# A change to a kernel

A Trainium2 kernel in raw Bass. Each change is traced through the code before it is run; then its result is given, and at the end why.

## The inputs

From the reference program:

~~~python
D_MODEL = 1024
BATCH = 1
SEQ = 512
DEPTH = 2
N_EVEN = (DEPTH + 1) // 2
N_ODD = DEPTH // 2
GDN_HEAD_DIM = 128
GDN_WIDTH = D_MODEL // 2
GDN_HEADS = GDN_WIDTH // GDN_HEAD_DIM
CONV_K = 4
CHUNK = 64
S5_WIDTH = D_MODEL - GDN_WIDTH
S5_GROUP = 16
S5_GROUPS = S5_WIDTH // S5_GROUP
S5_STATE = 64
SB_HEAD_DIM = 128
SB_HEADS = D_MODEL // SB_HEAD_DIM
QBLOCK = 128
FFN_HIDDEN = -(-8 * D_MODEL // (3 * 256)) * 256
EVEN_IN = 4 * GDN_WIDTH + 2 * GDN_HEADS + S5_WIDTH
NORM_EPS = 1e-6
kernel_name = "hybrid_gdn_s5_stickbreak_adaln"
~~~

The reference program's inputs, by name, type and shape:

~~~text
x: float32 [1, 512, 1024]
c: float32 [1, 1024]
ada_w: float32 [2, 1024, 6144]
ada_b: float32 [2, 6144]
norm_mix_w: float32 [2, 1024]
norm_ffn_w: float32 [2, 1024]
ffn_w_in: float32 [2, 1024, 5632]
ffn_w_out: float32 [2, 2816, 1024]
hy_w_in: float32 [1, 1024, 2568]
hy_conv_w: float32 [1, 4, 1536]
hy_a_log: float32 [1, 4]
hy_dt_bias: float32 [1, 4]
hy_head_norm_w: float32 [1, 128]
s5_lam_re: float32 [1, 32, 64]
s5_lam_im: float32 [1, 32, 64]
s5_log_dt: float32 [1, 32]
s5_b_re: float32 [1, 32, 64, 16]
s5_b_im: float32 [1, 32, 64, 16]
s5_c_re: float32 [1, 32, 16, 64]
s5_c_im: float32 [1, 32, 16, 64]
s5_d: float32 [1, 512]
s5_glu_w: float32 [1, 512, 512]
s5_glu_b: float32 [1, 512]
hy_w_out: float32 [1, 1024, 1024]
sb_w_in: float32 [1, 1024, 3072]
sb_w_out: float32 [1, 1024, 1024]
final_norm_w: float32 [1024]
~~~

## The kernel

This version passes the check below. Parts that the changes do not touch are left out, as marked.

~~~python
from contextlib import ExitStack
import numpy as np
import concourse.bass as bass
from concourse import mybir
F32 = mybir.dt.float32
F32R = mybir.dt.float32r
I32 = mybir.dt.int32
ALU = mybir.AluOpType
ACT = mybir.ActivationFunctionType
AX = mybir.AxisListType
P = 128
T = 512
D = 1024
KT = D // P
TT = T // P
# ... lines 16 to 28 left out
B_SB = B_FF0 + FF_UNITS
# ... lines 30 to 50 left out
def trunk(nc, x, c, ada_w, ada_b, norm_mix_w, norm_ffn_w, ffn_w_in, ffn_w_out, hy_w_in, hy_conv_w,
# ... lines 52 to 55 left out
    with ctx:
        base = -(-nc.sbuf_base // 64) * 64
        def at(name, offset, shape, dt=F32):
            return nc.alloc_sbuf_tensor_at(name, shape, dt, offset=base + round(offset * KB))
# ... lines 60 to 65 left out
        ff_hi = at("ff_hi", 96, [P, 12, T], F32R)
        ff_lo = at("ff_lo", 120, [P, 12, T], F32R)
        ada1_in = [at(f"ada1_in{s}", 144 + 12 * s, [P, 3072]) for s in range(2)]
        ada1_acc = at("ada1_acc", 168, [P, 3072])
        x_tok = at("x_tok", 64, [P, TT, D])
        lam = at("lam", 154, [16, 32, P])
        ada_first = [at(f"ada_first{g}", o, [P, 4, D]) for g, o in enumerate((96, 120, 138))]
# ... lines 73 to 114 left out
        o_n, o_z = gdn("o_n", 72), at("o_z", 80, [P, NH, T])
        mo_hi, mo_lo = at("mo_hi", 96, [P, NH, T], F32R), at("mo_lo", 112, [P, NH, T], F32R)
        sb_qk = at("sb_qk", 144, [P, 2, 4, T])
        sb_v = at("sb_v", 160, [P, TT, 4, P])
        zb = [at("zb0", 168, [P, 1280]), at("zb1", 136, [P, 1280])]
        e_b = at("e_b", 173, [P, 1280])
        sp_hi, sp_lo = at("sp_hi", 178, [P, 1280], F32R), at("sp_lo", 183, [P, 1280], F32R)
        w_b = at("w_b", 112, [P, 1280])
        ones_r, tril_r = at("ones_r", 117, [P, P], F32R), at("tril_r", 117.5, [P, P], F32R)
        ident_r, below_r = at("ident_r", 118, [P, P], F32R), at("below_r", 118.5, [P, P], F32R)
        out_tok = at("out_tok", 96, [P, TT, D])
        cursor = [190.0]
        def small(name, shape, dt=F32):
            t = at(name, cursor[0], shape, dt)
            cursor[0] += -(-int(np.prod(shape[1:])) // 8) * 8 * 4 / KB
            return t
        ident, ones, triu, tril, below = (small(n, [P, P])
                                          for n in ("ident", "ones", "triu", "tril", "below"))
        bd16 = small("bd16", [P, P])
        level = [small(f"level{i}", [P, P]) for i in range(3)]
        tmp = [small(f"tmp{i}", [P, T]) for i in range(2)]
        S = at("S", 194.5, [P, NH, P])
# ... lines 137 to 143 stand in the diff
        mod = small("mod", [P, 96])
        c_col, c_act = small("c_col", [P, 8]), small("c_act", [P, 8])
        n_scale = small("n_scale", [P, KT])
        cst = small("cst", [P, 2])
        ss, rstd = small("ss", [P, TT]), small("rstd", [P, TT])
        ba = small("ba", [P, TT, 8])
        beta, g_log, gc, gc_exp, k_fac, s_fac = (small(n, [P, TT, NH]) for n in (
            "beta", "g_log", "gc", "gc_exp", "k_fac", "s_fac"))
        g_t = [at(f"g_t{i}", 177.5 + 0.0625 * i, [P, TT, NH]) for i in range(2)]
        neg_a, dt_b = small("neg_a", [P, NH]), small("dt_b", [P, NH])
        qk_ss, qk_rn = small("qk_ss", [P, 2, NH, TT]), small("qk_rn", [P, 2, NH, TT])
        o_ss, o_rn = small("o_ss", [P, NH, TT]), small("o_rn", [P, NH, TT])
        q_pw = small("q_pw", [P, 2, SC, PAIRS])
        g_tq = at("g_tq", 176.0, [P, 4, PAIRS])
        bb_t = at("bb_t", 175.0, [P, PAIRS, GH])
        tmp_o = [sq, diag[:, :, :].rearrange("p c i -> p (c i)")]
        assert base + cursor[0] * KB <= nc.sbuf_usable_end, cursor
        EPS_C, ONE_C = cst[:, 0:1], cst[:, 1:2]
        CONV, NMIX, NFFN, NFIN, S5D, GLUB, HNW = 0, 48, 64, 80, 88, 92, 96
        banks = ctx.enter_context(nc.psum_tensor("banks", [P, 8, T], F32))
        bank = [banks[:, i, :] for i in range(8)]
        flat = banks[:, :, :].rearrange("p b t -> p (b t)")
# ... lines 166 to 171 left out
        block_done, block_free = sem("block_done"), sem("block_free")
        x_in, vec_in, c_in, lam_in, bc_in, gdn_in = (sem(n) for n in (
# ... lines 174 to 176 left out
        vec_t, vec_ready, c_ready = sem("vectors_turned"), sem("vectors_ready"), sem("c_ready")
# ... lines 178 to 182 left out
        ada_used, mod_sum, mod_done = sem("ada_tiles_used"), sem("mod_summed"), sem("mod_ready")
        sq_done, sq_added, ss_done = sem("squares_ready"), sem("squares_added"), sem("mean_square_ready")
        sd_done, diag_done, rb_done = sem("norm_root_ready"), sem("norm_diag_ready"), sem("norm_rows_ready")
        h_scaled, hi_norm, hn_done = sem("h_scaled"), sem("hn_hi_done"), sem("hn_done")
        dve_step, act_step, pool_step = sem("dve_steps"), sem("act_steps"), sem("pool_steps")
        dt_done, lam_exp, lam_trig, lam_done = (sem(n) for n in (
# ... lines 189 to 241 left out
        def ada_steps(eng, layer, n_f, body):
            if layer == 0:
# ... lines 244 to 246 left out
                if n_f > 10:
                    body(5, False)
            else:
                with eng.Fori(0, n_f // 2) as i:
# ... lines 251 to 253 left out
        def _(sp):
# ... lines 255 to 259 left out
            def cols(wt, col, k=KT, width=256):
                def views(s):
                    half = k // 2
                    dst = raw[s][:, 0:k * width].rearrange("p (k m) -> p k m", k=k)
                    src = wt[:, bass.ds(col, width)].rearrange("(k p) m -> p k m", p=P)
                    return [(dst[:, 0:half, :], src[:, 0:half, :]), (dst[:, half:k, :], src[:, half:k, :])]
                return views
            def ada0_tile(part, t):
                n = 8 * part + t
                if n >= 18:
                    sp.wait_ge(ada_used, n - 1)
                src = ada_w[0].rearrange("(p t) n -> p t n", t=8)[:, t, part * D:(part + 1) * D]
                sp.dma_start(ada0_in[n % 2][:, :], src).then_inc(ada0_ld[n % 2], 16)
# ... lines 273 to 277 left out
            for g in range(4):
# ... lines 279 to 281 left out
                sp.dma_start(ada_first[g][:, :, :], rows[:, :, (g // 2) * D:(g // 2 + 1) * D])\
# ... lines 283 to 288 left out
            for t in range(4):
                sp.wait_ge(block_free, B_U + t + 1)
# ... lines 291 to 297 left out
            for t in range(8):
                ada0_tile(2, t)
# ... lines 300 to 303 left out
            for n in range(4, 8):
                load_slot(n, n % 2, cols(w, 256 * (n - 2))(n % 2))
                if n < 6:
                    for t in range(4):
                        ada0_tile(3, 4 * (n - 4) + t)
            for n in range(8, 10):
                for t in ((0, 1), (2, 3, 4, 5))[n - 8]:
                    ada0_tile(4, t)
                load_slot(n, n % 2, cols(w, 256 * (n - 2))(n % 2))
            for t in (6, 7):
                ada0_tile(4, t)
            for t in range(8):
                ada0_tile(5, t)
# ... lines 317 to 332 left out
            def ffn(layer, slot):
                first = 0
                for half, n_f in enumerate(HALVES):
# ... lines 336 to 343 left out
                    with sp.Fori(0, n_f // 2) as i:
                        in_slots(i)
                    slot += n_f
                    rows = ffn_w_out[layer][first * P:(first + n_f) * P, :]
                    with sp.Fori(0, 2) as i:
                        for s in range(4):
                            load_slot(slot + 4 * i + s, s % 2,
                                      cols(rows, 512 * i + 128 * s, k=n_f, width=P)(s % 2))
                    slot += 8
                    first += n_f
            ffn(0, 16)
            with sp.Fori(0, 2) as i:
                for pair in range(2):
                    for kind in range(3):
                        s = (3 * pair + kind) % 2
                        load_slot(54 + 6 * i + 3 * pair + kind, s,
                                  cols(sb_w_in[0], kind * D + 256 * pair + 512 * i)(s))
            with sp.Fori(0, 2) as i:
                for s in range(2):
                    load_slot(66 + 2 * i + s, s, cols(sb_w_out[0], 512 * i + 256 * s)(s))
            ffn(1, 70)
            for t in range(TT):
                sp.wait_ge(fin_copied, KT)
                sp.dma_start(out[0].rearrange("(t p) d -> p t d", p=P)[:, t, :],
                             out_tok[:, t, :]).then_inc(out_sem, 16)
            sp.wait_ge(out_sem, 16 * TT)
        @block.tensor
        def _(pe):
            def pass3(o, lh, ll, rh, rl, first, last):
# ... lines 373 to 383 stand in the diff
            def slot_ready(n):
                pe.wait_ge(lo_done, n + 1)
            def four_blocks(slot, unit, rhs_hi, rhs_lo, k_tiles=KT, drained_units=3, first=False):
                for s in range(2):
                    slot_ready(slot + s)
                    for j in range(2):
                        r = 2 * s + j
                        if not first:
                            pe.wait_ge(block_free, unit + r - 3)
                        gemm(unit + r, r, s, j, rhs_hi, rhs_lo, k_tiles)
            def norm(n):
                pe.wait_ge(sq_added, 8 * (n + 1))
                for c_ in range(TT):
                    last = pe.matmul(bank[6][:, c_:c_ + 1], sq_sum[:, c_ * P:(c_ + 1) * P],
                                     ones[:, 0:1], start=True, stop=True)
                last.then_inc(ss_done, 1)
                pe.wait_ge(diag_done, n + 1)
                pe.matmul(bank[6][:, :], ones[:, :], diag[:, :, :].rearrange("p c i -> p (c i)"),
                          start=True, stop=True).then_inc(rb_done, 1)
            def mod_parts(part, accs, n_used):
                for n, acc in enumerate(accs):
                    pe.wait_ge(ada_used, n_used[n])
                    for k in range(KT):
                        m = 8 * (part + n) + k
                        last = pe.matmul(bank[7][:, m:m + 1], acc[:, k * P:(k + 1) * P], ones[:, 0:1],
                                         start=True, stop=True)
                last.then_inc(mod_sum, 1)
            pe.wait_ge(consts, 1)
            pe.wait_ge(x_in, 16 * TT)
            for k in range(KT):
                b = k % 4
                if k >= 4:
                    pe.wait_ge(x_done, k - 3)
                for t in range(TT):
# ... lines 418 to 423 stand in the diff
            pe.wait_ge(bc_in, 16 * 8)
            for part in range(2):
                for q in range(4):
# ... lines 427 to 439 stand in the diff
            for k in range(KT):
                pe.wait_ge(hn_done, k + 1)
                last = pass3(bank[5][0:8, :], w_ba_hi[:, k, :], w_ba_lo[:, k, :], hn_hi[:, k, :],
                             hn_lo[:, k, :], k == 0, k == KT - 1)
            last.then_inc(ba_rows, 1)
            four_blocks(0, B_U, hn_hi, hn_lo, first=True)
            pe.wait_ge(ba_copied, 1)
            pe.wait_ge(mod_done, 1)
            for t in range(TT):
                last = pe.transpose(bank[7][:, 300 + 8 * t:308 + 8 * t], ba_row[:, t * P:(t + 1) * P],
                                    ident[0:8, 0:8])
            last.then_inc(ba_sum, 1)
            pe.wait_ge(wt_done, 2)
            for q in range(8):
                src = (wt_re, wt_im)[q // 4]
                b = 4 + q % 2
                if q >= 2:
                    pe.wait_ge(w_done, q - 1)
                for r in range(4):
                    i = 4 * (q % 4) + r
                    last = pe.transpose(bank[b][:, r * P:(r + 1) * P],
                                        src[:, i, :, :].rearrange("p j h -> p (j h)"), ident[:, :])
# ... lines 462 to 486 left out
            for part in range(2):
                for hb in range(2):
                    b = 4 + 2 * part + hb
                    for r in range(8):
                        for par in range(2):
                            i = 8 * hb + r
                            last = pe.matmul(bank[b][64 * par:64 * par + 64, r * NC:(r + 1) * NC],
                                             w_in[:, part, i, 64 * par:64 * par + 64],
# ... lines 495 to 562 left out
            four_blocks(10, B_GLU, ys_hi, ys_lo, k_tiles=4)
# ... lines 564 to 611 left out
            for c_ in range(TT):
                for hd in range(NH):
                    if c_ == 0:
# ... lines 615 to 618 left out
                        pe.wait_ge(block_free, B_OUT0)
# ... lines 620 to 642 left out
            with pe.Fori(0, 2) as i:
                for s in range(2):
# ... lines 645 to 647 left out
                    for j in range(2):
                        r = 2 * s + j
                        pe.wait_ge(block_free, B_OUT0 + 4 * i + r - 3)
                        for k in range(KT):
                            last = pass3(bank[r][:, :], mh[:, k, j * P:(j + 1) * P],
                                         ml[:, k, j * P:(j + 1) * P], mix_hi[k], mix_lo[k],
                                         k == 0, k == KT - 1)
                        last.then_inc(block_done, 1)
            norm(1)
            def ffn(layer, slot, unit, n):
                for half, n_f in enumerate(HALVES):
                    with pe.Fori(0, n_f // 2) as i:
                        for s in range(2):
                            slot_ready(slot + 2 * i + s)
                            for two in range(2):
                                r = 2 * s + two
                                pe.wait_ge(block_free, unit + 4 * i + r - 3)
                                mh = whi[s][:, :].rearrange("p (k two m) -> p k two m", k=KT, two=2)
                                ml = wlo[s][:, :].rearrange("p (k two m) -> p k two m", k=KT, two=2)
                                for k in range(KT):
                                    if r == 0:
                                        pe.wait_ge(hn_done, 8 * n + k + 1)
                                    last = pass3(bank[r][:, :], mh[:, k, two, :], ml[:, k, two, :],
                                                 hn_hi[:, k, :], hn_lo[:, k, :], k == 0, k == KT - 1)
                                last.then_inc(block_done, 1)
                    slot, unit = slot + n_f, unit + 2 * n_f
# ... lines 674 to 685 stand in the diff
            pe.wait_ge(cons_r, 1)
            def project(p_, m):
                kind, j = m // 2, m % 2
                s, unit = (p_ + kind) % 2, B_SB + 6 * p_ + m
                if j == 0:
                    slot_ready(54 + 3 * p_ + kind)
                pe.wait_ge(block_free, unit - 1)
                mh = whi[s][:, :].rearrange("p (k m) -> p k m", k=KT)
                ml = wlo[s][:, :].rearrange("p (k m) -> p k m", k=KT)
                if kind < 2:
                    for k in range(KT):
                        if p_ == 0 and m == 0:
                            pe.wait_ge(hn_done, 16 + k + 1)
                        last = pass3(bank[7 - j][:, :], mh[:, k, j * P:(j + 1) * P],
                                     ml[:, k, j * P:(j + 1) * P], hn_hi[:, k, :], hn_lo[:, k, :],
                                     k == 0, k == KT - 1)
                else:
                    for tt in range(2):
                        t0 = (2 * j + tt) * P
                        for k in range(KT):
                            last = pass3(bank[7 - j][:, tt * 256:(tt + 1) * 256],
                                         hn_hi[:, k, t0:t0 + P], hn_lo[:, k, t0:t0 + P],
# ... lines 708 to 711 left out
            def scores(hd):
                if hd % 2 == 0:
                    pe.wait_ge(block_free, B_SB + 3 * hd + 6)
# ... lines 715 to 747 left out
            def out_block(m, k0, k1, last_part=True):
                s, j = (m // 2) % 2, m % 2
                if k0 == 0:
                    if j == 0:
                        slot_ready(66 + m // 2)
                    pe.wait_ge(block_free, B_OUT1 + m - 1)
                mh = whi[s][:, :].rearrange("p (k m) -> p k m", k=KT)
                ml = wlo[s][:, :].rearrange("p (k m) -> p k m", k=KT)
                for k in range(k0, k1):
                    last = pass3(bank[7 - j][:, :], mh[:, k, j * P:(j + 1) * P],
                                 ml[:, k, j * P:(j + 1) * P], ff_hi[:, k, :], ff_lo[:, k, :],
# ... lines 759 to 779 left out
                values(a)
                fill(4)
                values(b)
                fill(5)
            pe.wait_ge(sbo_done, 8)
            for m in range(KT):
                out_block(m, 6 if m < 2 else 0, KT)
            norm(3)
            ffn(1, 70, B_FF1, 3)
            norm(4)
            for k in range(KT):
                pe.wait_ge(h_scaled, 8 * 4 + k + 1)
                if k >= 4:
                    pe.wait_ge(fin_copied, k - 3)
                for t in range(TT):
                    last = pe.transpose(bank[k % 4][:, t * P:(t + 1) * P],
                                        tmp[k % 2][:, t * P:(t + 1) * P], ident[:, :])
                last.then_inc(fin_t, 1)
        @block.scalar
        def _(act):
            count = [0]
            def step(ins):
# ... lines 802 to 813 stand in the diff
               .then_inc(vec_in, 16)
            act.dma_start(vec_b[NFFN:NFFN + 16, :], norm_ffn_w.rearrange("l (k p) -> (l k) p", p=P))\
               .then_inc(vec_in, 16)
            act.dma_start(vec_b[NFIN:NFIN + 8, :], final_norm_w.rearrange("(k p) -> k p", p=P))\
               .then_inc(vec_in, 16)
            act.dma_start(vec_b[S5D:S5D + 4, :], s5_d[0].rearrange("(k p) -> k p", p=P)).then_inc(vec_in, 16)
            act.dma_start(vec_b[GLUB:GLUB + 4, :], s5_glu_b[0].rearrange("(k p) -> k p", p=P))\
# ... lines 821 to 829 stand in the diff
                if k > 0:
                    act.wait_ge(sq_added, k)
                act.activation(sq[:, :], bank[k % 4], ACT.Square).then_inc(x_done, 1)
# ... lines 833 to 840 stand in the diff
                for dst, b, scale in ((c_re, 4, 1.0), (nc_re, 4, -1.0), (nc_im, 5, -1.0)):
                    src = bank[b].rearrange("p (i two h) -> p i two h", two=2, h=GH)[rows, :, par, :]
                    last = act.activation(dst[rows, :, :], src, ACT.Copy, scale=scale)
            last.then_inc(c_done, 1)
            act.wait_ge(ba_in, 16)
            act.activation(w_ba_hi[:, :, :], w_ba[:, :, :], ACT.Copy).then_inc(ba_split, 1)
            def hi(n, s, width=2048, first=False):
                act.wait_ge(raw_in[s], raw_value(n))
                if not first:
                    act.wait_ge(block_done, 2 * (n - 1))
                act.activation(whi[s][:, 0:width], raw[s][:, 0:width], ACT.Copy).then_inc(hi_done, 1)
            def hi_at(n0, i, per, s, width=2048):
                act.wait_ge(raw_in[s], 32 * (n0 // 2 + 1) + 16 * per * i)
                act.wait_ge(block_done, 2 * (n0 - 1) + 2 * per * i)
# ... lines 855 to 864 stand in the diff
                    act.activation(hn_hi[:, k, :], tmp[k % 2][:, :], ACT.Identity,
                                   bias=mod[:, shift + k:shift + k + 1]).then_inc(hi_norm, 1)
            def norm(n, shift):
                norm_root(n)
                norm_hi(n, shift)
            def square(value, n, m, i=None):
                at_ = m if i is None else m + 4 * i
# ... lines 872 to 878 stand in the diff
                act.activation(dst[:, 1:SC + 1, :],
                               bank[4][:, 16 * n0:16 * n0 + 128].rearrange("p (k i) -> p k i", k=SC), ACT.Copy)
            act.activation(f_co[:, :, :], bank[4][:, 256:288].rearrange("p (k i) -> p k i", k=2),
                           ACT.Copy).then_inc(pw_done, 1)
            hi(1, 1, first=True)
            norm_hi(0, 0)
            act.wait_ge(ba_rows, 1)
            act.activation(ba_row[:, :], bank[5][0:8, :], ACT.Copy).then_inc(ba_copied, 1)
            act.wait_ge(gdn_in, 32)
            act.activation(neg_a[:, :], neg_a[:, :], ACT.Exp).then_inc(neg_a_done, 1)
            for r in range(4):
                act.wait_ge(block_done, B_U + r + 1)
                act.activation(u_perm[:, r, :, :], perm(bank[r]), ACT.Copy).then_inc(block_free, 1)
                if r % 2:
                    hi(2 + r // 2, r // 2)
            for q in range(8):
                act.wait_ge(wt_t_done, q + 1)
                if q == 4:
                    act.wait_ge(u_out, 64)
                act.activation(w_in[:, q // 4, 4 * (q % 4):4 * (q % 4) + 4, :],
                               bank[4 + q % 2].rearrange("p (i m) -> p i m", i=4), ACT.Copy)\
                   .then_inc(w_done, 1)
            act.wait_ge(g_abs, 1)
            step(act.activation(g_t[0][:, :, :], g_t[0][:, :, :], ACT.Exp, scale=-1.0))
            act.activation(g_t[0][:, :, :], g_t[0][:, :, :], ACT.Ln, bias=ONE_C).then_inc(g_ln, 1)
# ... lines 904 to 911 left out
            act.activation(gc_exp[:, :, :], gc[:, :, :], ACT.Exp)
            act.activation(k_fac[:, :, :], k_fac[:, :, :], ACT.Exp)
            act.activation(s_fac[:, :, :], s_fac[:, :, :], ACT.Exp).then_inc(gates, 1)
# ... lines 915 to 919 left out
            act.preload_act_table(ACT.Silu)
            for i in range(3):
                def tap(r):
                    act.wait_ge(block_done, B_QKV + 4 * i + r + 1)
                    w3 = vb[:, CONV + 36 + r + 4 * i:CONV + 37 + r + 4 * i]
                    act.activation(conv[:, i, r, :], bank[r], ACT.Identity, scale=w3).then_inc(conv_tap, 1)
                def silu(r):
                    act.wait_ge(block_free, B_QKV + 4 * i + r + 1)
                    act.activation(conv[:, i, r, :], conv[:, i, r, :], ACT.Silu).then_inc(silu_done, 1)
# ... lines 929 to 942 left out
            for r in range(4):
                act.wait_ge(block_done, B_Z + r + 1)
                act.activation(z_act[:, r, :], bank[r], ACT.Silu).then_inc(block_free, 1)
# ... lines 946 to 962 left out
            act.activation(qk_rn[:, :, :, :], qk_ss[:, :, :, :], ACT.Sqrt, bias=EPS_C).then_inc(qk_root, 1)
# ... lines 964 to 967 left out
            for hd in range(NH):
                wait_drained(act, "gr", hd)
                act.activation(dec[:, hd, :, :], dec[:, hd, :, :], ACT.Exp).then_inc(dec_exp, 1)
# ... lines 971 to 977 left out
            for r in range(4):
                if r >= 2:
                    act.wait_ge(glu_mul, r - 1)
                act.activation(tmp[r % 2][:, :], bank[r], ACT.Sigmoid,
                               bias=vb[:, GLUB + r:GLUB + r + 1]).then_inc(block_free, 1)
# ... lines 983 to 1005 left out
            act.activation(o_rn[:, :, :], o_ss[:, :, :], ACT.Sqrt, bias=EPS_C, scale=1.0 / P)\
# ... lines 1007 to 1010 left out
            def residual_blocks(unit, slot, n):
                with act.Fori(0, 2) as i:
                    for r in range(4):
                        if r % 2:
                            hi_at(slot + 2 + r // 2, i, 2, r // 2)
                        square(unit + 4 * i + r + 1, n, r, i)
            residual_blocks(B_OUT0, 12, 1)
            norm(1, 24)
            def ffn(layer, slot, unit, n):
                act.preload_act_table(ACT.Silu)
                hidden = FT * layer
                for half, n_f in enumerate(HALVES):
                    with act.Fori(0, n_f // 2) as i:
                        for s in range(2):
                            m = hidden + 2 * i + s
                            act.wait_ge(block_done, unit + 4 * i + 2 * s + 1)
                            act.activation(tmp[0][:, :], bank[2 * s], ACT.Silu).then_inc(gate_act, 1)
                            hi_at(slot + 2 + s, i, 2, s)
                            act.wait_ge(up_mul, m + 1)
                            act.activation(ff_hi[:, 2 * i + s, :], tmp[1][:, :], ACT.Copy)\
                               .then_inc(ff_hi_done, 1)
                    slot, unit, hidden = slot + n_f, unit + 2 * n_f, hidden + n_f
                    final = layer == 1 and half == 1
                    def body(i, last=False):
                        for s in range(4):
                            if not (last and s >= 2):
                                hi_at(slot + 2 + s, i, 4, s % 2, n_f * P if s < 2 else 2048)
                            if half == 1:
                                square(unit + 8 * i + 2 * s + 2, n + 1, s, i)
# ... lines 1040 to 1045 left out
                    slot, unit = slot + 8, unit + 16
# ... lines 1047 to 1051 left out
            norm(2, 48)
            act.preload_act_table(ACT.Ln)
            def projected(p_, m):
                kind, j, n = m // 2, m % 2, 2 * (p_ % 2)
                act.wait_ge(block_done, B_SB + 6 * p_ + m + 1)
                if kind < 2:
                    act.activation(sb_qk[:, kind, n + j, :], bank[7 - j], ACT.Copy,
                                   scale=float(P) ** -0.5 if kind == 0 else 1.0).then_inc(block_free, 1)
                else:
                    act.activation(sb_v[:, 2 * j:2 * j + 2, n:n + 2, :],
                                   bank[7 - j].rearrange("p (t h d) -> p t h d", t=2, h=2), ACT.Copy)\
                       .then_inc(block_free, 1)
# ... lines 1064 to 1066 left out
            def scores(hd):
# ... lines 1068 to 1072 left out
                act.activation(e_b[:, :], e_b[:, :], ACT.Exp).then_inc(sbe, 1)
                act.wait_ge(sbe, hd + 1)
                act.activation(e_b[:, :], e_b[:, :], ACT.Ln, bias=ONE_C).then_inc(sb_spe, 1)
# ... lines 1076 to 1080 left out
            def weights_of(hd):
                act.wait_ge(sb_w, hd + 1)
                act.activation(w_b[:, :], w_b[:, :], ACT.Exp).then_inc(sb_p, 1)
            def out_hi(hd):
                act.wait_ge(sb_o, hd + 1)
                act.activation(ff_hi[:, hd, :], bank[hd % 2], ACT.Copy).then_inc(sbo_hi, 1)
# ... lines 1087 to 1108 left out
            norm(3, 72)
            ffn(1, 70, B_FF1, 3)
            norm_root(4)
# ... lines 1112 to 1117 left out
        def _(dve):
            count = [0]
            ahead = [None]
            def step(ins):
                count[0] += 1
                ins.then_inc(dve_step, 1)
                dve.wait_ge(dve_step, count[0] if ahead[0] is None else count[0] + ahead[0])
# ... lines 1125 to 1128 left out
            def L(i, n=1):
                return lam[:, i, :] if n == 1 else lam[:, i:i + n, :]
            dve.wait_ge(dt_done, 1)
            dt_bc = lam[:, 14, 0:2].unsqueeze(2).to_broadcast([16, 2, GP])
# ... lines 1133 to 1160 left out
            def ada0_tile(part, t):
                n = 8 * part + t
                acc = ada0_acc[part % 2]
                if n == 0:
                    dve.wait_ge(c_ready, 1)
                if t == 0 and part % 2 == 0 and part > 0:
                    dve.wait_ge(mod_sum, part // 2)
                if n < 16:
                    dve.wait_ge(first_ld[n // 4], 16)
                    src = ada_first[n // 4][:, n % 4, :]
                else:
                    dve.wait_ge(ada0_ld[n % 2], 16 * (n // 2 - 7))
                    src = ada0_in[n % 2][:, :]
                if t == 0:
                    TS(acc[:, :], src, c_act[:, t:t + 1], None, MUL).then_inc(ada_used, 1)
                else:
                    dve.wait_ge(ada_used, n)
                    STT(acc[:, :], src, c_act[:, t:t + 1], acc[:, :], MUL, ADD)\
                        .then_inc(ada_used, 1)
            def mod_parts(n, part, parts=2):
                dve.wait_ge(mod_sum, n + 1)
                c_ = slice(8 * part, 8 * (part + parts))
# ... lines 1183 to 1186 left out
            def lo(n, s, width=2048):
                dve.wait_ge(hi_done, n + 1)
                TTO(wlo[s][:, 0:width], raw[s][:, 0:width], whi[s][:, 0:width].bitcast(F32), SUB)\
                    .then_inc(lo_done, 1)
            def norm_diag(n):
                dve.wait_ge(sd_done, n + 1)
                step(dve.reciprocal(rstd[:, :], rstd[:, :]))
                for c_ in range(TT):
                    last = TS(diag[:, c_, :], ident[:, :], rstd[:, c_:c_ + 1], None, MUL)
# ... lines 1196 to 1204 left out
                    if n == 4:
                        if k >= 2:
                            dve.wait_ge(fin_t, k - 1)
                        w_ = vb[:, scale_w + k:scale_w + k + 1]
                    else:
                        if k >= 2:
                            dve.wait_ge(hn_done, 8 * n + k - 1)
                        w_ = n_scale[:, k:k + 1]
                    STT(tmp[k % 2][:, :], h[:, k, :], w_, bank[6], MUL, MUL).then_inc(h_scaled, 1)
                def rest(k):
                    dve.wait_ge(hi_norm, 8 * n + k + 1)
                    STT(hn_lo[:, k, :], tmp[k % 2][:, :], mod[:, shift + k:shift + k + 1],
                        hn_hi[:, k, :].bitcast(F32), ADD, SUB).then_inc(hn_done, 1)
                for k in range(KT):
                    scaled(k)
                    if n < 4 and k >= 1:
                        rest(k - 1)
                if n < 4:
                    rest(KT - 1)
            def norm(n, scale_w, shift):
                norm_diag(n)
# ... lines 1226 to 1241 stand in the diff
            dve.wait_ge(bc_in, 16 * 8)
            f_re = f_co[:, 0, :].unsqueeze(2).to_broadcast([P, PAIRS, GH])
            f_im = f_co[:, 1, :].unsqueeze(2).to_broadcast([P, PAIRS, GH])
            t0 = bb_t[:, :, :]
            step(TTO(t0, b_im[:, :, :], f_im, MUL))
            step(TTO(bb_re[:, :, :], b_re[:, :, :], f_re, MUL))
            step(TTO(bb_re[:, :, :], bb_re[:, :, :], t0, SUB))
            step(TTO(t0, b_re[:, :, :], f_im, MUL))
            step(TTO(bb_im[:, :, :], b_im[:, :, :], f_re, MUL))
            TTO(bb_im[:, :, :], bb_im[:, :, :], t0, ADD).then_inc(bb_done, 1)
            pr = pw_re[:, 0:SC, :][:, ::-1, :].rearrange("p k i -> p i k")
            pi = pw_im[:, 0:SC, :][:, ::-1, :].rearrange("p k i -> p i k")
            dve.wait_ge(c_t, 1)
            dve.wait_ge(pw0_done, 1)
            dve.wait_ge(bb_done, 1)
            for part, (a_, b_, dst, op) in enumerate(((pr, pi, wt_re, SUB), (pi, pr, wt_im, ADD))):
                if part:
                    dve.wait_ge(wt_done, 1)
                for half in range(2):
                    ii = slice(8 * half, 8 * half + 8)
                    def b4(x_):
                        return x_[:, ii, :].unsqueeze(2).to_broadcast([P, 8, SC, GH])
                    def p4(x_):
                        return x_[:, ii, :].unsqueeze(3).to_broadcast([P, 8, SC, GH])
                    d_ = dst[:, ii, :, :]
                    t_ = wt_t[:, :].rearrange("p (i j h) -> p i j h", i=8, j=SC)
                    step(TTO(t_, b4(bb_im), p4(b_), MUL))
                    step(TTO(d_, b4(bb_re), p4(a_), MUL))
                    last = TTO(d_, d_, t_, op)
                    if half == 0:
                        step(last)
                last.then_inc(wt_done, 1)
            dve.wait_ge(ba_sum, 1)
            step(dve.tensor_copy(ba[:, :, :], bank[7][:, 300:332].rearrange("p (c n) -> p c n", c=TT)))
            dve.wait_ge(gdn_in, 32)
            dve.wait_ge(neg_a_done, 1)
            a4 = ba[:, :, NH:2 * NH]
            step(TTO(a4, a4, dt_b[:, :].unsqueeze(1).to_broadcast([P, TT, NH]), ADD))
            step(TS(g_t[0][:, :, :], a4, -1.0, None, MUL))
            TTO(g_t[0][:, :, :], g_t[0][:, :, :], a4, MAX).then_inc(g_abs, 1)
            lo(2, 0)
            lo(3, 1)
            dve.wait_ge(g_ln, 1)
# ... lines 1285 to 1297 stand in the diff
                    for s in range(1, 4):
                        w_ = CONV + 12 * (3 - s) + 4 * i + r
                        d_ = conv[:, i, r, s:T]
                        last = STT(d_, bank[r][:, 0:T - s], vb[:, w_:w_ + 1], d_, MUL, ADD)
                        if s < 3:
                            step(last)
                    last.then_inc(block_free, 1)
                    if r == 1:
                        lo(4 + 2 * i, 0)
                    if r == 3:
                        lo(5 + 2 * i, 1)
                    if i != 1:
                        ada0_tile(3 + i // 2, 2 * r)
                        ada0_tile(3 + i // 2, 2 * r + 1)
                if i == 1:
                    mod_parts(1, 2)
            for t in range(8):
                ada0_tile(5, t)
            lo(10, 0, 1024)
            lo(11, 1, 1024)
            mod_parts(2, 4)
            def product(name, hd):
# ... lines 1320 to 1369 left out
            for r in range(4):
                dve.wait_ge(block_free, B_GLU + r + 1)
# ... lines 1372 to 1377 left out
            lo(12, 0)
            lo(13, 1)
# ... lines 1380 to 1428 left out
            def residual(value, b, gate, m, units=1):
                dve.wait_ge(block_done, value)
                STT(h[:, m, :], bank[b], mod[:, bass.ds(gate + m, 1)], h[:, m, :], MUL, ADD)\
                    .then_inc(block_free, units)
            def residual_blocks(unit, slot, n, gate, banks_of=(0, 1, 2, 3)):
                with dve.Fori(0, 2) as i:
                    for r in range(4):
                        m = 4 * i + r
                        residual(unit + 4 * i + r + 1, banks_of[r], gate, m)
                        if r % 2:
                            lo(slot + 2 + r // 2 + 2 * i, r // 2)
                        add_square(n, m)
            residual_blocks(B_OUT0, 12, 1, 16)
            norm(1, NFFN, 24)
            def ffn(layer, slot, unit, n, gate):
                hidden = FT * layer
                for half, n_f in enumerate(HALVES):
# ... lines 1446 to 1449 left out
                    def hidden_tiles(i, with_ada):
                        for s in range(2):
                            m = hidden + 2 * i + s
                            dve.wait_ge(block_done, unit + 4 * i + 2 * s + 2)
                            dve.wait_ge(gate_act, m + 1)
                            dve.wait_ge(block_free, unit + 4 * i + 2 * s)
                            TTO(tmp[1][:, :], tmp[0][:, :], bank[2 * s + 1], MUL).then_inc(up_mul, 1)
                            lo(slot + 2 + 2 * i + s, s)
                            dve.wait_ge(ff_hi_done, m + 1)
                            TTO(ff_lo[:, 2 * i + s, :], tmp[1][:, :], ff_hi[:, 2 * i + s, :].bitcast(F32), SUB)\
                                .then_inc(block_free, 2)
                            if with_ada:
                                dve.wait_ge(ada1_ld[s], 64 * half + 16 * i)
                                dve.wait_ge(ada_used, 46 + 8 * half + s + 2 * i)
                                STT(ada1_acc[:, :], ada1_in[s][:, :], c_act[:, bass.ds(i * 2 + (s - 2), 1)],
                                    ada1_acc[:, :], MUL, ADD).then_inc(ada_used, 1)
                    ada_steps(dve, layer, n_f, hidden_tiles)
                    slot, unit, hidden = slot + n_f, unit + 2 * n_f, hidden + n_f
                    if layer == 0:
                        mod_parts(3 + half, 6 + 3 * half, 3)
                    def body(i, last=False):
                        for s in range(4):
                            m = 4 * i + s
                            residual(unit + 8 * i + 2 * s + 2, s, gate, m, units=2)
                            if not (last and s >= 2):
                                lo(slot + 2 + s + 4 * i, s % 2, n_f * P if s < 2 else 2048)
# ... lines 1476 to 1483 left out
                    slot, unit = slot + 8, unit + 16
            ffn(0, 16, B_FF0, 1, 40)
            norm(2, NMIX + 8, 48)
# ... lines 1487 to 1501 left out
            def out_lo(hd):
                dve.wait_ge(sbo_hi, hd + 1)
                TTO(ff_lo[:, hd, :], bank[hd % 2], ff_hi[:, hd, :].bitcast(F32), SUB).then_inc(sbo_done, 1)
            def next_lo(p_, kind):
                if p_ < 4:
                    n = 56 + 3 * p_ + kind
                    lo(n, n % 2)
# ... lines 1509 to 1524 left out
            norm(3, NFFN + 8, 72)
            ffn(1, 70, B_FF1, 3, 88)
            norm(4, NFIN, None)
        @block.gpsimd
        def _(pool):
            count = [0]
            def step(ins, extra=None):
                count[0] += 1
                ins.then_inc(pool_step, 1)
                pool.wait_ge(pool_step, count[0] if extra is None else count[0] + extra)
# ... lines 1535 to 1538 left out
            pool.memset(EPS_C, EPS)
# ... lines 1540 to 1565 left out
            for part, src in enumerate((s5_c_re, s5_c_im)):
                rows = src[0].rearrange("(q g) h p -> (g h) q p", q=4)
                for two in range(2):
                    pool.dma_start(c_raw[:, part, :, 64 * two:64 * two + 64], rows).then_inc(bc_in, 16)
# ... lines 1570 to 1574 left out
            def L(i):
                return lam[:, i, :]
# ... lines 1577 to 1589 left out
            for src, by, dst, n in ((0, 0, 1, 1), (0, 1, 2, 2), (0, 3, 4, 4)):
                ar, ai = lam[:, 16 + src:16 + src + n, :], lam[:, 24 + src:24 + src + n, :]
                br = lam[:, 16 + by:17 + by, :].to_broadcast([16, n, P])
                bi = lam[:, 24 + by:25 + by, :].to_broadcast([16, n, P])
                dr, di = lam[:, 16 + dst:16 + dst + n, :], lam[:, 24 + dst:24 + dst + n, :]
                t0 = lam[:, 0:n, :]
# ... lines 1596 to 1612 left out
            for dst, a_, b_ in ((v_re, c_re, nc_im), (v_im, nc_im, nc_re)):
# ... lines 1614 to 1617 left out
                if dst is v_re:
# ... lines 1619 to 1694 left out
            for half in range(2):
                with pool.Fori(1, 5) as i:
                    for s in range(2):
                        pool.wait_ge(ada_used, 45 + 8 * half + s + 2 * i)
                        pool.wait_ge(block_done, B_FF0)
                        src = ada_w[1].rearrange("(p t) n -> p (t n)", t=8)[
                            :, bass.ds(i * (2 * 6 * D) + (s - 2) * 6 * D + half * 3 * D, 3 * D)]
# ... lines 1702 to 1706 left out
def kernel(**inputs):
# ... lines 1708 to 1716 left out
    args.append(nc.dram_tensor("out_0_dram", (1, T, D), F32, kind="ExternalOutput").ap())
# ... lines 1718 to 1720 left out
~~~

## The check

Each version is built for the chip and then run in the instruction-level simulator with its race detector on. The run must end, and the outputs must be finite and agree with the reference within bounds. A version can fail by a data race, a semaphore race, a deadlock, NaN or inf, wrong values, a read of memory that it has not written, or a refusal by the build. The simulator fills memory that was never written with NaN and refuses most reads of bytes that still belong to an earlier tile.

## Change 1, to the kernel above

~~~diff
--- before.py
+++ after.py
@@ -137,7 +137,7 @@
         sq = small("sq", [P, T])
         sq_sum = small("sq_sum", [P, T])
         diag = small("diag", [P, TT, P])
-        vec_a, vec_b = at("vec_a", 202.5, [96, P]), at("vec_b", 203.0, [97, P])
+        vec_a, vec_b = at("vec_a", 174.0, [96, P]), at("vec_b", 174.5, [97, P])
         ba_row = at("ba_row", 202.5, [8, T])
         vb = small("vb", [P, 97])
         ada_bias = small("ada_bias", [P, 96])
@@ -373,11 +373,13 @@
                 pe.matmul(o, lh, rh, start=first, stop=False)
                 pe.matmul(o, lh, rl, start=False, stop=False)
                 return pe.matmul(o, ll, rh, start=False, stop=last)
-            def gemm(unit, b, s, j, rhs_hi, rhs_lo, k_tiles=KT, width=256, pitch=None, units=1):
+            def gemm(unit, b, s, j, rhs_hi, rhs_lo, k_tiles=KT, width=256, units=1, last_tile=None):
                 mh = whi[s][:, 0:k_tiles * width].rearrange("p (k m) -> p k m", k=k_tiles)
                 ml = wlo[s][:, 0:k_tiles * width].rearrange("p (k m) -> p k m", k=k_tiles)
                 c0, c1 = j * P, (j + 1) * P
                 for k in range(k_tiles):
+                    if last_tile is not None and k == k_tiles - 1:
+                        pe.wait_ge(block_free, last_tile)
                     last = pass3(bank[b][:, :], mh[:, k, c0:c1], ml[:, k, c0:c1],
                                  rhs_hi[:, k, :], rhs_lo[:, k, :], k == 0, k == k_tiles - 1)
                 last.then_inc(block_done, units)
@@ -418,6 +420,7 @@
                     last = pe.transpose(bank[b][:, t * P:(t + 1) * P], x_tok[:, t, k * P:(k + 1) * P],
                                         ident[:, :])
                 last.then_inc(x_t, 1)
+            norm(0)
             pe.wait_ge(vec_in, 16 * 8)
             pe.transpose(bank[7][:, 96:192], vec_a[:, :], ident[0:96, 0:96])
             pe.transpose(bank[7][:, 192:289], vec_b[:, :], ident[0:97, 0:97]).then_inc(vec_t, 1)
@@ -427,13 +430,13 @@
                     last = pe.transpose(bank[4 + part][:, q * P:(q + 1) * P], c_raw[:, part, q, :],
                                         ident[:, :])
             last.then_inc(c_t, 1)
-            norm(0)
             pe.wait_ge(lam_done, 1)
             pe.wait_ge(c_done, 1)
             for n in range(18):
                 row = (16 + n) if n < 16 else 12 + (n - 16)
                 last = pe.transpose(bank[4][:, 16 * n:16 * n + 16], lam[:, row, :], ident[0:16, 0:16])
             last.then_inc(lam_t, 1)
+            pe.wait_ge(vec_ready, 1)
             mod_parts(0, ada0_acc, (8, 16))
             pe.wait_ge(c_done, 1)
             pe.wait_ge(ba_split, 2)
@@ -674,12 +677,12 @@
                     if layer == 0:
                         mod_parts(6 + 3 * half, [ada1_acc[:, r * D:(r + 1) * D] for r in range(3)],
                                   [56 + 8 * half] * 3)
-                    pe.wait_ge(block_free, unit)
                     with pe.Fori(0, 2) as i:
                         for s in range(4):
                             slot_ready(slot + 4 * i + s)
                             pe.wait_ge(block_free, unit + 8 * i + 2 * s - 3)
-                            gemm(0, s, s % 2, 0, ff_hi, ff_lo, n_f, P, units=2)
+                            gemm(0, s, s % 2, 0, ff_hi, ff_lo, n_f, P, units=2,
+                                 last_tile=unit if s == 0 else None)
                     slot, unit = slot + 8, unit + 16
             ffn(0, 16, B_FF0, 1)
             norm(2)
@@ -802,12 +805,19 @@
                 count[0] += 1
                 ins.then_inc(act_step, 1)
                 act.wait_ge(act_step, count[0])
+            def norm_root(n):
+                act.wait_ge(ss_done, n + 1)
+                act.activation(rstd[:, :], bank[6][:, 0:TT], ACT.Sqrt, bias=EPS_C, scale=1.0 / D)\
+                   .then_inc(sd_done, 1)
             act.dma_start(lam[:, 0, :], s5_lam_re[0].rearrange("(i two) p -> i (two p)", two=2))\
                .then_inc(lam_in, 16)
             act.dma_start(lam[:, 1, :], s5_lam_im[0].rearrange("(i two) p -> i (two p)", two=2))\
                .then_inc(lam_in, 16)
             act.dma_start(lam[:, 14, 0:2], s5_log_dt[0].rearrange("(i two) -> i two", two=2))\
                .then_inc(lam_in, 16)
+            act.dma_start(c_col[:, :], c[0].rearrange("(p t) -> p t", t=8)).then_inc(c_in, 16)
+            act.wait_ge(lam_in, 48)
+            act.activation(lam[:, 14, 0:2], lam[:, 14, 0:2], ACT.Exp).then_inc(dt_done, 1)
             act.dma_start(vec_b[CONV:CONV + 48, :], hy_conv_w[0].rearrange("j (b p) -> (j b) p", p=P))\
                .then_inc(vec_in, 16)
             act.dma_start(vec_b[NMIX:NMIX + 16, :], norm_mix_w.rearrange("l (k p) -> (l k) p", p=P))\
@@ -821,9 +831,8 @@
                .then_inc(vec_in, 16)
             act.dma_start(vec_b[HNW:HNW + 1, :], hy_head_norm_w).then_inc(vec_in, 16)
             act.dma_start(vec_a[:, :], ada_b.rearrange("l (k p) -> (l k) p", p=P)).then_inc(vec_in, 16)
-            act.dma_start(c_col[:, :], c[0].rearrange("(p t) -> p t", t=8)).then_inc(c_in, 16)
-            act.wait_ge(lam_in, 48)
-            act.activation(lam[:, 14, 0:2], lam[:, 14, 0:2], ACT.Exp).then_inc(dt_done, 1)
+            act.wait_ge(c_in, 16)
+            act.activation(c_act[:, :], c_col[:, :], ACT.Silu).then_inc(c_ready, 1)
             for k in range(KT):
                 act.wait_ge(x_t, k + 1)
                 act.activation(h[:, k, :], bank[k % 4], ACT.Copy)
@@ -833,8 +842,7 @@
             act.wait_ge(lam_exp, 1)
             act.activation(lam[:, 10, :], lam[:, 8, :], ACT.Sin)
             act.activation(lam[:, 11, :], lam[:, 7, :], ACT.Sin).then_inc(lam_trig, 1)
-            act.wait_ge(c_in, 16)
-            act.activation(c_act[:, :], c_col[:, :], ACT.Silu).then_inc(c_ready, 1)
+            norm_root(0)
             act.wait_ge(c_t, 1)
             for par in range(2):
                 rows = slice(64 * par, 64 * par + 64)
@@ -855,10 +863,6 @@
                 act.activation(whi[s][:, 0:width], raw[s][:, 0:width], ACT.Copy).then_inc(hi_done, 1)
             def raw_value(n):
                 return 32 * (n // 2 + 1)
-            def norm_root(n):
-                act.wait_ge(ss_done, n + 1)
-                act.activation(rstd[:, :], bank[6][:, 0:TT], ACT.Sqrt, bias=EPS_C, scale=1.0 / D)\
-                   .then_inc(sd_done, 1)
             def norm_hi(n, shift):
                 for k in range(KT):
                     act.wait_ge(h_scaled, 8 * n + k + 1)
@@ -872,7 +876,6 @@
                 act.wait_ge(block_free, value)
                 act.wait_ge(sq_added, 8 * n + at_)
                 act.activation(sq[:, :], h[:, at_, :], ACT.Square).then_inc(sq_done, 1)
-            norm_root(0)
             hi(0, 0, first=True)
             act.wait_ge(lam_t, 1)
             for dst, n0 in ((pw_re, 0), (pw_im, 8)):
@@ -1226,16 +1229,17 @@
                 norm_apply(n, scale_w, shift)
             for k in range(KT):
                 add_square(0, k)
+                ada0_tile(0, k)
             norm_diag(0)
             dve.wait_ge(vec_t, 1)
             dve.tensor_copy(ada_bias[:, :], bank[7][:, 96:192])
             dve.tensor_copy(vb[:, :], bank[7][:, 192:289]).then_inc(vec_ready, 1)
+            lo(0, 0)
+            for t in range(8):
+                ada0_tile(1, t)
             dve.wait_ge(ba_split, 1)
             TTO(w_ba_lo[:, :, :], w_ba[:, :, :], w_ba_hi[:, :, :].bitcast(F32), SUB).then_inc(ba_split, 1)
-            for part in range(2):
-                for t in range(8):
-                    ada0_tile(part, t)
-                lo(part, part)
+            lo(1, 1)
             mod_parts(0, 0)
             norm_apply(0, NMIX, 0)
             dve.wait_ge(pw_done, 1)
@@ -1285,13 +1289,13 @@
             step(STT(g_t[1][:, :, :], a4, 0.0, g_t[0][:, :, :], MAX, ADD))
             STT(g_log[:, :, :], g_t[1][:, :, :], -1.0,
                 neg_a[:, :].unsqueeze(1).to_broadcast([P, TT, NH]), MUL, MUL).then_inc(g_done, 1)
-            for t in range(8):
-                ada0_tile(2, t)
             dve.wait_ge(gc_sum, 1)
             step(dve.tensor_copy(gc[:, :, :], bank[7][:, 340:356].rearrange("p (c n) -> p c n", c=TT)))
             dve.tensor_copy(s_fac[:, :, :], bank[7][:, 356:372].rearrange("p (c n) -> p c n", c=TT))
             TTO(k_fac[:, :, :], bank[7][:, 356:372].rearrange("p (c n) -> p c n", c=TT), gc[:, :, :], SUB)\
                 .then_inc(gc_diff, 1)
+            for t in range(8):
+                ada0_tile(2, t)
             for i in range(3):
                 for r in range(4):
                     dve.wait_ge(conv_tap, 4 * i + r + 1)
~~~

### Trace

1. Hunks in order.
- a. `vec_a`, `vec_b` move from 202.5/203.0 KiB to 174.0/174.5 KiB.
- b. `gemm` loses `pitch` and gains `last_tile`, a `block_free` wait before the last k tile.
- c, d. PE `norm(0)` (bank 6) moves ahead of the vec transposes (bank 7) and the c transposes (banks 4, 5). `pe.wait_ge(vec_ready, 1)` is added before `mod_parts(0, ...)`.
- e. PE ffn: `wait_ge(block_free, unit)` is dropped, and `last_tile=unit` is passed for s == 0.
- f, g. ACT: `norm_root` is defined earlier. The `c_col` DMA and the dt Exp precede the vec DMAs. Silu (`c_ready`) precedes the x loop.
- h, i, j. ACT `norm_root(0)` moves before `wait_ge(c_t, 1)`.
- k. DVE: `ada0_tile(0, k)` goes into the `add_square` loop, `lo(0, 0)` goes before part 1 and before the `ba_split` step, and `lo(1, 1)` comes after.
- l. DVE: `ada0_tile(2, t)` moves after the `gc_sum` block.

2. New addresses. Each vec row is 128 fp32 = 512 B, so `vec_a` covers 174.0 to 174.5 and `vec_b` covers 174.5 to 175.0. Printed neighbours:
- `lam` is 32×128×4 B = 16 KiB, 154 to 170. Clear.
- `bb_t` starts at 175.0, `g_tq` at 176, `g_t` at 177.5. Clear.
- `ada1_acc` (168 to 180) and `e_b` (173 to 178) overlap, but are written in FFN 0 and layer 1. Those writers, DVE and ACT, have long since passed waits behind `vec_t`.
- `ada_first` prints offsets 96, 120, 138, each 16 KiB, ending at 154. The loop `for g in range(4)` needs a fourth, and its definition is left out, as are lines 73 to 114 (`ada0_acc`, `c_raw`, `w_ba`, `b_re` and others).

The DMAs write the vec tensors under their own names, and PE reads them after `wait_ge(vec_in, 16 * 8)`. No printed tensor that is live early touches 174 to 175. The unprinted ones cannot be checked.

3. PE ffn, down projection. `block_free` reaches `unit` when the last hidden tile's `ff_lo` TTO does `.then_inc(block_free, 2)`. Take U = unit.
- i=0, s=0: the bank wait is U-3. Hidden pairs increment by 2, so this needs U-2, meaning hidden tiles 0..n_f-2 are complete in `ff_hi` and `ff_lo`. The `ff_lo` TTO itself waits for `ff_hi_done`. Reads for k < n_f-1 are therefore ordered.
- Is bank 0 free? n_f is even (loops over n_f // 2), so the last hidden tile has s=1 and uses banks 2 and 3. Tile n_f-2 used banks 0 and 1. ACT's Silu read of bank 0 precedes `gate_act`, DVE waits on that, and the `ff_lo` TTO follows the multiply that read bank 1 through `up_mul` and `ff_hi_done`. U-2 covers both banks.
- k = n_f-1 waits for U before reading the last tile.
- s=1: U-1 needs U, which was already observed. s=2, bank 2: U+1 needs U+2. s=3: U+3 needs U+4.
- i=1, s=0: the wait is U+5, then `last_tile` U, which is already met.

Is U-3 an ambiguous value? The wait line is unchanged, but previously it stood behind the stronger wait on U. It is now met at a step from U-4 to U-2, both made by DVE in a chain, since `dve.wait_ge(block_free, unit + 4 * i + 2 * s)` precedes each tile. One incrementer in a fixed order gives a single increment that meets it. The s=2 wait of U+1 against double increments has the same shape. For layer 0 the PE `mod_parts` before it also waits on `ada_used` 56 + 8·half. Can U be reached without PE progress? All hidden matmuls were issued earlier, so it can.

The `gemm` calls use keywords or stop at `k_tiles`/`width`, so dropping `pitch` shifts no printed argument.

4. PE `norm(0)` early. It waits for `sq_added` ≥ 8. DVE's loop runs `add_square(0, k)` and then `ada0_tile(0, k)`.
- n=0 waits for `c_ready`, which ACT now raises before its x loop after `c_in` ≥ 16. No cycle arises with `act.wait_ge(sq_added, k)`.
- n=0..3 wait on `first_ld[0]` and n=4..7 on `first_ld[1]`. These come from SP DMAs near the start. Lines 279 to 281 may hold a wait and are left out. `x_tok` covers 64 to 80 KiB and does not overlap the printed `ada_first` tiles.
- `ada_used` order stays n = 0..7, then 8..15, each waiting on `ada_used` ≥ n.

After `ss_done`, ACT must reach `norm_root(0)`. It first passes `wait_ge(lam_exp, 1)`, the same point it passed before in order to reach the old position. That chain runs from `dt_done` through the DVE prologue and does not involve PE's printed early code. Then `sd_done` leads to DVE `norm_diag(0)`, `diag_done`, and PE's second matmul. In the old ACT order `wait_ge(c_t, 1)` preceded `norm_root(0)`, which would now form a cycle with PE; the move of `norm_root(0)` ahead of `c_t` removes it.

5. `EPS_C` in the Sqrt is written by Pool's memset. PE waits on `consts` first, and ACT's `ss_done` follows from PE, so the read is ordered provided the memset lies under `consts` (lines 1540 to 1565 are left out). The earlier position also reached it through PE chains.

6. Banks. The Trainium skill page "PSUM — Partial Sum Buffer" states that two engines on one bank × quadrant collide even at disjoint columns.
- Bank 6: PE write, then ACT read after `ss_done`, then PE write after `diag_done`. Ordered.
- Bank 7: DVE copies columns 96:289 after `vec_t`. Previously PE's `mod_parts` waited on `ada_used` 8, which followed those copies. Now 8 is reached before them, so that order is lost, and the new `pe.wait_ge(vec_ready, 1)` restores it. The increment rides on the second copy, and the same page gives VectorE's queue as strict FIFO; that gives issue order for the first copy, and `ada_used` 16 follows both. The first accumulator's matmuls rest on `vec_ready` alone for this order.
- Banks 4, 5: the c transposes are the first writers, ACT reads after `c_t`, and the lam transposes wait on `c_done`. Unchanged.

7. `ba_row` at 202.5 to 204.5 no longer aliases the vec tensors. Its ordering need against them disappears.

8. `lo(0, 0)` waits for `hi_done` ≥ 1. ACT reaches `hi(0, 0, first=True)` after `c_t`, `ba_in` and `raw_in[0]`. PE raises `c_t` after `diag_done`, `vec_in` and `bc_in`, and DVE gave `diag_done` earlier. `lo(1, 1)` needs `hi(1, 1)`, which comes after `lam_t`. PE raises `lam_t` before its `vec_ready` and `ada_used` waits. `ba_split` still goes 1 (ACT) then 2 (DVE after its wait). No cycle.

9. ACT neighbours. The Exp on `lam[:, 14, 0:2]` follows `lam_in` ≥ 48, the full count of three DMAs. The Silu follows `c_in` ≥ 16. DVE reads `c_act` after `c_ready`.

10. `ada0_tile(2, t)` later on DVE. DVE now waits for `gc_sum` before consuming tiles 16 to 23. SP stalls at n=18 on `ada_used` ≥ 17, and slots 4 onward are issued after those tiles. Does `gc_sum` need slot 4 or later, or `mod_parts(1)` on PE? The PE lines that raise it (462 to 486 or later) are left out. On ACT, the gate Exps after `gc_diff` precede the QKV taps, and DVE in the old order already waited on `gc_sum` before `lo(4, 0)`, so no gemm on slot 4 can precede it. `mod_parts(1)` needs parts 2 and 3, and part 3 came after `gc_sum` already. SP lines 300 to 303 are left out. The printed lines form no cycle.

11. Weighing. No printed line gives a certain fault. Open points are an unprinted tensor over 174 to 175 KiB and an unprinted SP load behind the part-2 tiles. The riskiest new accesses are the early down-projection write to bank 0, closed by `block_free` ≥ U-3, the read of the last hidden tile, closed by `last_tile=unit`, and the bank 7 matmuls, closed by `pe.wait_ge(vec_ready, 1)`. The forecast is a pass, with a data race as the next most likely outcome.

Verdict before the run: it passes the check (chance of passing: 62 in 100).

### Result

The version passed the check.

## Why change 1 passed

A near version failed with a data race:

~~~text
PsumBankConflict: PSUM bank conflict (core 0): PE WRITE(banks) and the earlier DVE READ(banks) both use PSUM bank 7, partitions 0-31, and nothing orders them: the earlier instruction is DVE instruction #60 and engine PE is only synchronized with DVE instructions through #58.
Prior Instruction I-6894 : DVE TensorCopy out=[dt.float32@vb_164_set:[[97, 128], [1, 97]]] in=[dt.float32@banks_set+3776:[[4096, 128], [1, 97]]]  update:S[vectors_ready]++1
[cut]
~~~

From that version to this one:

~~~diff
--- before.py
+++ after.py
@@ -437,4 +437,5 @@
                 last = pe.transpose(bank[4][:, 16 * n:16 * n + 16], lam[:, row, :], ident[0:16, 0:16])
             last.then_inc(lam_t, 1)
+            pe.wait_ge(vec_ready, 1)
             mod_parts(0, ada0_acc, (8, 16))
             pe.wait_ge(c_done, 1)
@@ -1234,9 +1235,9 @@
             dve.tensor_copy(ada_bias[:, :], bank[7][:, 96:192])
             dve.tensor_copy(vb[:, :], bank[7][:, 192:289]).then_inc(vec_ready, 1)
-            dve.wait_ge(ba_split, 1)
-            TTO(w_ba_lo[:, :, :], w_ba[:, :, :], w_ba_hi[:, :, :].bitcast(F32), SUB).then_inc(ba_split, 1)
             lo(0, 0)
             for t in range(8):
                 ada0_tile(1, t)
+            dve.wait_ge(ba_split, 1)
+            TTO(w_ba_lo[:, :, :], w_ba[:, :, :], w_ba_hi[:, :, :].bitcast(F32), SUB).then_inc(ba_split, 1)
             lo(1, 1)
             mod_parts(0, 0)
~~~

The weakest place is PSUM bank 7. DVE reads `bank[7][:, 96:192]` and `bank[7][:, 192:289]`, while PE's `mod_parts(0, ada0_acc, (8, 16))` writes columns 0 to 15 of that bank. The deciding rule is on the Trainium skill page "PSUM — Partial Sum Buffer": two engines on one bank and quadrant collide even at disjoint columns. The message applies the same rule.

Before the change, all of `ada0_tile` part 0 followed the two copies on DVE, so PE's wait for `ada_used` 8 ordered its writes behind them. The change moves `ada0_tile(0, k)` into the `add_square` loop, so 8 is reached before the copies. The added `pe.wait_ge(vec_ready, 1)` restores the order, because `vec_ready` is raised by the `vb` copy.

The near version lacks that wait. Its message names I-6894, the `vb` copy, as DVE instruction #60, with PE synchronized only through #58. Offset 3776 is 7×512+192, the start of `bank[7][:, 192:289]`. The message is cut before the PE write. In the printed code, PE's next write to bank 7 after the vec transposes is the first matmul of `mod_parts(0, ...)`, whose own wait is `ada_used` 8. The second hunk only moves the `ba_split` step, which comes after the two copies in both versions and names no PSUM bank. On a chip the skill page gives a collision error and wrong reads if the two overlap (not run).

The trace in hindsight. Step 6 decided it: it found the order lost with `ada_used` 8 and the restoring `pe.wait_ge(vec_ready, 1)`. One clause of step 4 is false: not every tile waits on `ada_used` ≥ n, because the branch `if t == 0` has no such wait, so n = 0 and n = 8 do not wait on it. It did not affect the outcome, since n = 8 starts a new sum in the other accumulator.

Steps 2, 4, 5 and 10 rested on left-out lines; step 3 assumed an even `n_f`, with `HALVES` unprinted. For the simulator, the pass settles the doubts about an unprinted tensor over 174 to 175 KiB, the `EPS_C` read, and a cycle through `gc_sum`. Step 6 left the `ada_bias` copy resting on issue order behind `vec_ready`; the checker accepted that, which says nothing about the chip (not run).

To carry over. When work that raises a counting semaphore moves earlier on an engine, list the accesses that the old position ordered implicitly, including reads at other columns of a PSUM bank that the waiting engine writes next, and find the wait that now orders each.
